# A change to a kernel

A Trainium2 kernel in Tile for eight cores. Each change is traced through the code before it is run; then its result is given, and at the end why.

## The inputs

From the reference program:

~~~python
D_MODEL = 1024
BATCH = 1
SEQ = 256
DEPTH = 1
GRID_W = 64
CTX_LEN = 256
MIX_WIDTH = D_MODEL // 2
HEAD_DIM = 64
GQA_HEADS = MIX_WIDTH // HEAD_DIM
GQA_KV_HEADS = GQA_HEADS // 4
NA_HEADS = MIX_WIDTH // HEAD_DIM
NA_WIN_ROWS = 8
NA_WIN_COLS = 16
FOURIER_WIDTH = MIX_WIDTH
FOURIER_GROUPS = 4
FOURIER_GROUP_DIM = FOURIER_WIDTH // FOURIER_GROUPS
CONV_WIDTH = MIX_WIDTH
CONV_KERNEL = 31
N_BRANCHES = 4
N_EXPERTS = 16
N_EXPERT_GROUPS = 4
EXPERTS_PER_GROUP = N_EXPERTS // N_EXPERT_GROUPS
TOP_K = 2
EXPERT_FF = D_MODEL // 2
Q_BLOCK = 128
ROPE_THETA = 10000.0
EPS = 1e-6
ATTN_SCALE = HEAD_DIM ** -0.5
GQA_Q_WIDTH = GQA_HEADS * HEAD_DIM
GQA_KV_WIDTH = GQA_KV_HEADS * HEAD_DIM
NA_WIDTH = NA_HEADS * HEAD_DIM
PROJ_SIZES = (GQA_Q_WIDTH, GQA_KV_WIDTH, GQA_KV_WIDTH, NA_WIDTH, NA_WIDTH, NA_WIDTH,
              FOURIER_WIDTH, 2 * CONV_WIDTH, N_BRANCHES * D_MODEL)
PROJ_SPLITS = tuple(int(v) for v in np.cumsum(PROJ_SIZES)[:-1])
def setup_float32(seed: int = 0) -> dict:
    key = jax.random.key(0)
    ks = jax.random.split(key, 22)
    D = D_MODEL
    def nrm(k, shape, std):
        return jax.random.normal(k, shape, jnp.float32) * std
    return {
        "x": nrm(ks[0], (BATCH, SEQ, D), 1.0),
        "c": nrm(ks[1], (BATCH, D), 1.0),
        "ctx": nrm(ks[2], (BATCH, CTX_LEN, D), 1.0),
        "c_ctx": nrm(ks[3], (D,), 1.0),
        "w_mod": nrm(ks[4], (DEPTH, D, 6 * D), 0.5 * D ** -0.5),
        "b_mod": nrm(ks[5], (DEPTH, 6 * D), 0.02),
        "norm1_g": 1.0 + nrm(ks[6], (DEPTH, D), 0.02),
        "norm2_g": 1.0 + nrm(ks[7], (DEPTH, D), 0.02),
        "w_in": nrm(ks[8], (DEPTH, D, IN_WIDTH), D ** -0.5),
        "q_norm_g": 1.0 + nrm(ks[9], (DEPTH, HEAD_DIM), 0.02),
        "k_norm_g": 1.0 + nrm(ks[10], (DEPTH, HEAD_DIM), 0.02),
        "na_rpb": nrm(ks[11], (DEPTH, NA_HEADS, 2 * NA_WIN_ROWS - 1, 2 * NA_WIN_COLS - 1), 0.02),
        "conv_w": nrm(ks[12], (DEPTH, CONV_KERNEL, CONV_WIDTH), CONV_KERNEL ** -0.5),
        "conv_b": nrm(ks[13], (DEPTH, CONV_WIDTH), 0.01),
        "conv_norm_g": 1.0 + nrm(ks[14], (DEPTH, CONV_WIDTH), 0.02),
        "w_branch": nrm(ks[15], (DEPTH, N_BRANCHES, MIX_WIDTH, D), MIX_WIDTH ** -0.5),
        "w_out": nrm(ks[16], (DEPTH, D, D), D ** -0.5),
        "w_router": nrm(ks[17], (D, N_EXPERTS), D ** -0.5),
        "router_bias": nrm(ks[18], (N_EXPERTS,), 0.01),
        "w_expert_gu": nrm(ks[19], (DEPTH, N_EXPERTS, D, 2 * EXPERT_FF), D ** -0.5),
        "w_expert_down": nrm(ks[20], (DEPTH, N_EXPERTS, EXPERT_FF, D), EXPERT_FF ** -0.5),
        "final_norm_g": 1.0 + nrm(ks[21], (D,), 0.02),
    }
def setup_float32(seed=0):
    import zlib
    import numpy as np
    out = dict(_drawn_inputs(seed))
    spreads = {}
    factors = {'norm1_g': 5.516,
     'q_norm_g': 5.938,
     'k_norm_g': 8.0,
     'na_rpb': 64.0,
     'conv_b': 28.343,
     'conv_norm_g': 38.879,
     'final_norm_g': 7.511,
     'norm2_g': 7.797,
     'router_bias': 3.606}
    for name, (base, spread) in spreads.items():
        noise = np.random.default_rng([zlib.crc32(name.encode()), seed]).standard_normal(out[name].shape)
        drawn = base * np.exp(spread * noise) if base else spread * noise
        out[name] = __import__('jax').numpy.asarray(drawn.astype(out[name].dtype))
    for name, factor in factors.items():
        out[name] = (out[name] * factor).astype(out[name].dtype)
    return out
def setup_inputs():
    return {k: jnp.asarray(v).astype(jnp.bfloat16) for k, v in setup_float32(0).items()}
~~~

## The kernel

This version passes the check below. Parts that the changes do not touch are left out, as marked.

~~~python
import numpy as np
import ml_dtypes
from concourse import mybir
import concourse.bass as bass
BF = mybir.dt.bfloat16
F32 = mybir.dt.float32
A = mybir.AluOpType
F = mybir.ActivationFunctionType
X = mybir.AxisListType.X
G8 = [list(range(8))]
W8 = ("core_a", "core_b", "hbm")
EPS = 1e-6
NEG = -1e30
def input_shard_spec():
    return {
        "x": (None, W8, None),
        "ctx": (None, W8, None),
        "c": (None, W8),
        "c_ctx": (W8,),
        "w_mod": (None, W8, None),
        "na_rpb": (None, W8, None, None),
        "conv_w": (None, None, W8),
        "conv_b": (None, W8),
        "conv_norm_g": (None, W8),
        "w_branch": (None, None, None, W8),
        "w_expert_gu": (None, W8, None, None),
        "w_expert_down": (None, W8, None, None),
    }
def _consts():
    bf = ml_dtypes.bfloat16
    c = {}
    i64 = np.eye(64)
    dup = np.block([[i64, i64], [i64, i64]])
    rev = np.zeros((128, 128))
    for a in range(2):
        for q in range(64):
            rev[a * 64 + q, a * 64 + 63 - q] = 1.0
    c["cb"] = np.concatenate([np.eye(128), rev, dup, np.ones((128, 128))], 1).astype(bf)
    t = np.arange(256)
    inv = 10000.0 ** (-np.arange(16, dtype=np.float64) / 16)
    ang = np.concatenate([(t // 64)[:, None] * inv, (t % 64)[:, None] * inv], -1)
    cos, sin = np.cos(ang), np.sin(ang)
    cd = np.repeat(cos, 2, axis=1)
    sd = np.stack([-sin, sin], -1).reshape(256, 64)
    rope = np.stack([cd, sd], 1).reshape(2, 128, 2, 64).transpose(1, 0, 2, 3).reshape(128, 256).astype(np.float32)
    th = 2 * np.pi * ((t[:, None] * t[None, :]) % 256) / 256
    cs = np.concatenate([np.cos(th)[:, 0:129], np.sin(th)[:, 0:129]], 1)
    c["dftl"] = cs.reshape(2, 128, 258).transpose(1, 0, 2).reshape(128, 516).astype(np.float32)
    d = np.arange(128)
    td = 2 * np.pi * ((d[:, None] * d[None, :]) % 128) / 128
    sc = 1.0 / np.sqrt(256 * 128)
    hv = []
    for h in range(2):
        cc = np.cos(td)[:, h * 64:h * 64 + 64] * sc
        ss = -np.sin(td)[:, h * 64:h * 64 + 64] * sc
        hv.append(np.concatenate([cc, cc, ss, ss], 1))
    c["dftd"] = np.concatenate(hv, 0).astype(np.float32)
    m = np.full((64, 64), NEG)
    for q in range(64):
        s = min(max(q - 8, 0), 48)
        m[63 - q, s:s + 16] = 0.0
    c["fcs"] = np.concatenate([rope, np.concatenate([m, m], 0)], 1).astype(np.float32)
    return c
def kernel(tc, ins, outs):
    nc = tc.nc
    V, S, P, T, SP = nc.vector, nc.scalar, nc.gpsimd, nc.tensor, nc.sync
    K = {k: nc.inline_tensor(v, name="k_" + k) for k, v in _consts().items()}
    pid = nc.sync.partition_id()
    ET = mybir.EngineType
    with tc.sbuf_pool(name="sb", bufs=1) as sb, tc.psum_pool(name="ps", bufs=8) as pp, \
            tc.manual_schedule(engines={ET.PE, ET.SP, ET.Pool, ET.DVE, ET.Activation}):
        n_ = [0]
        TAGS = {}
        for grp in (["wgu0", "OR"], ["YY", "wgu1"], ["wm2", "wd1"], ["wq", "wd0"], ["hr1", "wo0"], ["HT00", "msd"],
                    ["xn", "gt"], ["dftl", "act"], ["junk", "f1s"], ["Pb00", "u"], ["Pb01", "uhl"],
                    ["Pb10", "x1"], ["Pb11", "h2"], ["QK0", "xo"], ["QK1", "x2"], ["QK2", "gd"], ["QK3", "gb"],
                    ["PT0", "ob"], ["hf0", "zt"], ["hf1", "zth"], ["zs", "zy"], ["hs00", "h2b"], ["hs01", "h2l"],
                    ["GC", "zb0"], ["dftd", "xT"], ["GS", "yfn"], ["QB0", "gz0"], ["QB1", "gz1"], ["QB2", "gz2"], ["QB3", "gz3"]):
            for g in grp:
                TAGS[g] = "T_" + grp[0]
        def st(shape, dt=F32, name=None):
            n_[0] += 1
            name = name or f"t{n_[0]}"
            if name in TAGS:
                return sb.tile(shape, dt, name=name, tag=TAGS[name])
            return sb.tile(shape, dt, name=name)
        def pt(shape, dt=F32):
            n_[0] += 1
            return pp.tile(shape, dt, name=f"p{n_[0]}", tag="ps")
        def bc(ap, pos, shape):
            return ap.unsqueeze(pos).to_broadcast(shape)
        def after(dst, src):
            P.tensor_copy(dst, src)
        cf = st([128, 2], BF, "cf")
        SP.dma_start(out=cf[:, 0:1], in_=ins["c"].rearrange("o p -> p o"))
        P.dma_start(out=cf[:, 1:2], in_=ins["c_ctx"][:].unsqueeze(1))
        wm1 = st([128, 2048], BF, "wm1")
        SP.dma_start(out=wm1[:], in_=ins["w_mod"][0, :, 0:2048])
        xs = st([64, 1024], BF, "xs")
        S.dma_start(out=xs[0:32, :], in_=ins["x"][0])
        S.dma_start(out=xs[32:64, :], in_=ins["ctx"][0])
        cb = st([128, 512], BF, "cb")
        identb, revb, dupb, onesb = (cb[:, i * 128:(i + 1) * 128] for i in range(4))
        va = st([64, 128], BF, "va")
        SP.dma_start(out=va[0:48, :], in_=ins["b_mod"][0].rearrange("(r f) -> r f", f=128))
        for i, nm in enumerate(["norm1_g", "norm2_g"]):
            SP.dma_start(out=va[48 + 8 * i:56 + 8 * i, :], in_=ins[nm][0].rearrange("(r f) -> r f", f=128))
        SP.dma_start(out=cb[:, 0:128], in_=K["cb"][:, 0:128])
        win = ins["w_in"][0].rearrange("(k p) f -> p k f", p=128)
        wq = st([128, 8, 6, 64], BF, "wq")
        wab = st([128, 8, 256], BF, "wab")
        SP.dma_start(out=wq[:, :, 0, :], in_=win[:, :, bass.ds(pid * 64, 64)])
        for i in range(2):
            SP.dma_start(out=wq[:, :, 2 + 2 * i, :], in_=win[:, :, bass.ds((pid // 4) * 64 + (512 + 128 * i), 64)])
        for i in range(3):
            SP.dma_start(out=wq[:, :, 1 + 2 * i, :], in_=win[:, :, bass.ds(pid * 64 + (768 + 512 * i), 64)])
        fcs = st([128, 320], F32, "fcs")
        gqk = st([128, 2, 64], BF, "gqk")
# ... lines 119 to 123 left out
        V.memset(epst[:], EPS)
        dmy = st([128, 4], F32, "dmy")
        S.activation(dmy[:, 0:1], epst[:], F.Tanh)
        onesf = st([128, 128], F32, "onesf")
        V.memset(onesf[:], 1.0)
# ... lines 129 to 131 left out
        V.memset(jk[:], 0.0)
        def warm(n, dst=None):
            jp = pt([128, 512])
            for _ in range(n):
                T.matmul(jp[:], jk[:, 0:128], jk[:], start=True, stop=True)
        warm(6)
        Zh = st([128, 288], BF, "Zh")
        Zl = st([128, 288], BF, "Zl")
        V.memset(Zh[:], 0.0)
        V.memset(Zl[:], 0.0)
        mr = st([128, 8, 32], F32, "mr")
        hr = [[st([128, 8, 8, 32], BF, f"hr0{l}") for l in range(2)]]
        hr1 = st([128, 2, 8, 8, 32], BF, "hr1")
        hr.append([hr1[:, 0], hr1[:, 1]])
        zqr = st([128, 8, 2], F32, "zqr")
        mr2 = st([128, 8, 32], F32, "mr2")
        YY = st([128, 4, 8, 256], BF, "YY")
        ur = st([128, 8, 32], F32, "ur")
        HM = st([128, 2, 8, 4, 32], BF, "HM")
        GR = st([128, 8, 64], BF, "GR")
        mrv = st([128, 2048], BF, "mrv")
        outs1 = [mr[:], hr[0][0][:], hr[0][1][:], hr1[:], zqr[:], mr2[:], YY[:], ur[:], HM[:], GR[:], mrv[:]]
        with tc.collective(replica_groups=G8, shared_outs=outs1, sems=19) as cc:
            sem = list(cc.sems)
            def allgather(dst, src, i):
                cc.remote_dma_broadcast_einops(dst, src, remote_sem=sem[i], repeat="R p f -> S p R f")
            def alltoall(dst, src, i):
                cc.remote_dma_broadcast_einops(dst, src, remote_sem=sem[i], rearrange="R p S f -> S p R f")
            cth = st([128, 2])
            S.activation(cth[:], cf[:], F.Tanh, scale=0.5)
            csil = st([128, 2])
            c4 = st([128, 2, 2], BF)
            V.scalar_tensor_tensor(out=c4[:, 0, :], in0=cth[:], scalar=1.0, in1=cf[:], op0=A.add, op1=A.mult)
            V.scalar_tensor_tensor(out=csil[:], in0=cth[:], scalar=1.0, in1=cf[:], op0=A.add, op1=A.mult)
            V.tensor_tensor(out=c4[:, 1, :], in0=csil[:], in1=c4[:, 0, :], op=A.subtract)
            c4f = c4[:].rearrange("p l s -> p (l s)")
            mp = pt([128, 16, 2, 2])
            for i in range(16):
                T.matmul(mp[:, i].rearrange("p l s -> p (l s)"), wm1[:, i * 128:(i + 1) * 128], c4f, start=True, stop=True)
            vps = pt([128, 64], BF)
            T.transpose(vps[:], va[:], identb[0:64, 0:64])
            warm(3)
            xn = st([64, 1024], F32, "xn")
            junk = st([64, 1024], BF, "junk")
# ... lines 176 to 178 left out
            m1 = st([128, 16, 2], F32, "m1")
            V.tensor_reduce(m1[:], mp[:].rearrange("p t l s -> p t s l"), axis=X, op=A.add)
            allgather(mr[:], m1[:].rearrange("p t s -> p (t s)"), 0)
            ms = st([64, 1])
            V.tensor_tensor(out=ms[:], in0=ssq[:, 0:1], in1=ssq[:, 1:2], op=A.add)
            V.tensor_scalar(ms[:], ms[:], 1.0 / 1024, EPS, op0=A.mult, op1=A.add)
            rs = st([64, 1])
            P.tensor_tensor(out=rs[:], in0=ms[:], in1=mhalf[0:64, 0:1], op=A.pow)
            identf = st([128, 128], F32, "identf")
            V.tensor_copy(identf[:], identb)
            vc = st([128, 64], F32, "vc")
            V.tensor_copy(vc[:], vps[:])
            bp1 = st([128, 48], F32, "bp1")
            V.tensor_copy(bp1[:], vc[:, 0:48])
            for k in (1, 4):
                V.tensor_scalar(bp1[:, 8 * k:8 * k + 8], vc[:, 8 * k:8 * k + 8], 1.0, None, op0=A.add)
            V.tensor_scalar(xn[:, 0:576], xs[:, 0:576], rs[:], None, op0=A.mult)
            S.mul(xn[:, 576:1024], xs[:, 576:1024], rs[:])
            xnp = pt([128, 8, 2, 32])
            for k in range(8):
                T.transpose(xnp[:, k].rearrange("p s j -> p (s j)"), xn[:, k * 128:(k + 1) * 128], identf[0:64, 0:64])
            warm(8)
            cc.wait_inc(sem[0], 16, acquire=[mr[:]])
            mred = st([128, 16, 2], F32, "mred")
            V.tensor_reduce(mred[:].rearrange("p t s -> p (t s)"), mr[:].rearrange("p r f -> p f r"), axis=X, op=A.add)
            Am = st([128, 8, 2])
            V.scalar_tensor_tensor(out=Am[:], in0=mred[:, 8:16, :], scalar=0.5, in1=bc(bp1[:, 8:16], 2, [128, 8, 2]), op0=A.mult, op1=A.add)
            V.tensor_tensor(out=Am[:], in0=Am[:], in1=bc(vc[:, 48:56], 2, [128, 8, 2]), op=A.mult)
            Bm = st([128, 8, 2])
            V.scalar_tensor_tensor(out=Bm[:], in0=mred[:, 0:8, :], scalar=0.5, in1=bc(bp1[:, 0:8], 2, [128, 8, 2]), op0=A.mult, op1=A.add)
            for s in range(2):
                hf = st([128, 8, 32], F32, f"hf{s}")
# ... lines 211 to 219 left out
            HT = [[st([128, 16, 4, 32], BF, f"HT{s}{t}") for t in range(2)] for s in range(2)]
            def fill(s, l):
                for t in range(2):
                    V.tensor_copy(HT[s][t][:, 8 * l:8 * l + 8], hr[s][l][:, 4 * t:4 * t + 4].rearrange("p r k j -> p k r j"))
            def lhs(s, t, l, k):
                return HT[s][t][:, l * 8 + k].rearrange("p r j -> p (r j)")
            def proj(dst, w, s, t, ls):
                for l in ls:
                    for k in range(8):
                        T.matmul(dst, lhs(s, t, l, k), w(k), start=(l == 0 and k == 0), stop=(l == 1 and k == 7))
            cc.wait_inc(sem[1], 16, acquire=[hr[0][0][:]])
            fill(0, 0)
            Px = [pt([128, 384]) for _ in range(2)]
# ... lines 233 to 236 left out
            proj(Px[1][:], wqx, 0, 1, [0])
            cc.wait_inc(sem[2], 16, acquire=[hr[0][1][:]])
            SP.dma_start(out=fcs[:], in_=K["fcs"][:])
            SP.dma_start(out=gqk[:, 0, :], in_=ins["q_norm_g"][0].partition_broadcast(128))
# ... lines 241 to 261 left out
            GC = st([128, 2, 2, 64], F32, "GC")
            GS = st([128, 2, 2, 64], F32, "GS")
# ... lines 264 to 268 left out
            proj(Px[1][:], wqx, 0, 1, [1])
            cc.wait_inc(sem[3], 16, acquire=[hr[1][0][:]])
            fill(1, 0)
            cc.wait_inc(sem[4], 16, acquire=[hr[1][1][:]])
            fill(1, 1)
            wm2 = st([128, 4096], BF, "wm2")
# ... lines 275 to 286 left out
            VV = st([128, 4, 2, 132], BF, "VV")
            V.memset(VV[:, :, :, 64:65], 1.0)
            QK = [st([128, 4, 64], F32, f"QK{t}") for t in range(4)]
            QB = [st([128, 2, 5, 64], BF, f"QB{t}") for t in range(4)]
# ... lines 291 to 293 left out
            def take_v(t, vsrc):
                S.copy(VV[:, t, :, 0:64], vsrc)
                V.tensor_tensor(out=VV[:, t, :, 66:130], in0=vsrc, in1=VV[:, t, :, 0:64], op=A.subtract)
            def split(t):
                i0 = 0 if t < 2 else 1
                src = QK[t][:].rearrange("p (i h) c -> p h i c", h=2)[:, :, i0:2]
                hi = QB[t][:, :, 0:4:2][:, :, i0:2]
                lo = QB[t][:, :, 1::3][:, :, i0:2]
                V.tensor_copy(hi, src)
                V.tensor_tensor(out=lo, in0=src, in1=hi, op=A.subtract)
                S.copy(QB[t][:, :, 3], QB[t][:, :, 2])
            def qk_transposes(t):
                ts = slice(t * 128, t * 128 + 128)
                for h in range(2):
                    if t < 2:
                        T.transpose(qtp[:, h, ts], QB[t][:, h, 0:2].rearrange("p a c -> p (a c)"), identb)
                    T.transpose(khp[:, h, ts], QB[t][:, h, 2:4].rearrange("p a c -> p (a c)"), identb)
                    T.transpose(klp[:, h, ts], QB[t][:, h, 4], identb)
# ... lines 312 to 360 left out
            def proj_a(t):
                pa = pt([128, 256])
                proj(pa[:], wqa, 0, t, [0, 1])
                return pa
            def glu(pa):
                th = st([128, 64])
                S.activation(th[:], pa[:, 64:128], F.Tanh, scale=0.5)
                z = st([128, 2, 64])
                V.scalar_tensor_tensor(out=z[:], in0=bc(th[:], 1, [128, 2, 64]), scalar=1.0, in1=bc(pa[:, 0:64], 1, [128, 2, 64]), op0=A.add, op1=A.mult)
                S.copy(fu[:, len(z2)], pa[:, 128:256])
                z2.append(z)
# ... lines 372 to 397 left out
            def scores(hd, t):
# ... lines 399 to 409 left out
                return sp_
            def softmax(hd, t, sp_):
                nm = st([128, 1])
                V.reduce_max(nm[:], sp_[:], axis=X, negate=True)
                Pb[hd, t] = st([128, 512], BF, f"Pb{hd}{t}")
                S.activation(Pb[hd, t][:], sp_[:], F.Exp, bias=nm[:])
# ... lines 416 to 440 left out
            def load_wo(h, c):
                SP.dma_start(out=wo[h][:, c:c + 2], in_=ins["w_out"][0].rearrange("(k p) d -> p k d", p=128)[:, 4 * h + c:4 * h + c + 2])
# ... lines 443 to 450 left out
            gps = {}
            def gate(n, l):
                if l == 0 and n % 2 == 0:
                    gps[n // 2] = pt([128, 2, 256])
                gp = gps[n // 2]
                for k in range(8):
                    T.matmul(gp[:, n % 2].rearrange("p (r j) -> p r j", r=8), wg[:, k, n], hr[0][l][:, :, k, :], start=(l == 0 and k == 0), stop=(l == 1 and k == 7))
                if l == 1 and n % 2 == 1:
                    S.activation(gt[:, n - 1:n + 1], gp[:], F.Tanh, scale=0.5)
            zps = {}
            def zmul(n):
                zps[n] = pt([128, 256])
                for r in range(8):
                    T.matmul(zps[n][:], wb[:, n, r], YY[:, n, r], start=(r == 0), stop=(r == 7))
            def gated(n):
                w = st([128, 256], F32, f"gz{n}")
                V.scalar_tensor_tensor(out=w[:], in0=gt[:, n], scalar=1.0, in1=zps[n][:], op0=A.add, op1=A.mult)
                return w
            PTs = [st([128, 4, 256], BF, f"PT{hd}") for hd in range(2)]
            def ptrans(hd, t):
                pT = pt([128, 4, 128], BF)
                for k in range(4):
                    T.transpose(pT[:, k], Pb[hd, t][:, k * 128:k * 128 + 128], identb)
                (V.tensor_copy if t == 0 else S.copy)(PTs[hd][:, :, t * 128:t * 128 + 128], pT[:])
            yy = {}
            def pv(hd, t):
                yp = pt([128, 66])
                for k in range(4):
                    pk = PTs[hd][:, k, t * 128:t * 128 + 128]
                    T.matmul(yp[:, 0:65], pk, VV[:, k, hd, 0:65], start=(k == 0), stop=False)
                    T.matmul(yp[:, 0:64], pk, VV[:, k, hd, 66:130], start=False, stop=(k == 3))
                rd = st([128, 1])
                V.reciprocal(rd[:], yp[:, 64:65])
                yy[hd, t] = st([128, 2, 64], BF)
                S.mul(yy[hd, t][:, 0], yp[:, 0:64], rd[:])
                return yp, rd
            def pv_lo(hd, t, yp, rd):
                V.scalar_tensor_tensor(out=yy[hd, t][:, 1], in0=yp[:, 0:64], scalar=rd[:], in1=yy[hd, t][:, 0], op0=A.mult, op1=A.subtract)
# ... lines 489 to 491 left out
            f1s = st([128, 258], F32, "f1s")
            S.copy(f1s[:], f1[:])
            gate(2, 0)
            gate(2, 1)
            zq = pt([128, 2])
            for t in range(2):
                T.matmul(zq[:, t:t + 1], zsb[:, t * 128:t * 128 + 128], onesb[:, 0:1], start=True, stop=True)
            zqs = st([128, 2], F32, "zqs")
            V.tensor_copy(zqs[:], zq[:])
            allgather(zqr[:], zqs[:], 5)
            after(wo[0][0:1, 2, 0:1], zqs[0:1, 0:1])
            load_wo(0, 2)
            load_wo(1, 0)
            load_wo(1, 2)
            ptrans(0, 0)
            ptrans(0, 1)
            cc.wait_inc(sem[5], 16, acquire=[zqr[:]])
            zss = st([128, 2])
            V.tensor_reduce(zss[:], zqr[:].rearrange("p r f -> p f r"), axis=X, op=A.add)
            V.tensor_scalar(zss[:], zss[:], 1.0 / 512, EPS, op0=A.mult, op1=A.add)
            zr = st([128, 2])
            P.tensor_tensor(out=zr[:], in0=zss[:], in1=mhalf[:, 0:2], op=A.pow)
            def emit_y(n, src):
                y = st([128, 256], BF, f"y{n}")
                V.tensor_copy(y[:], src)
                V.tensor_tensor(out=y[64:128, :], in0=src[64:128], in1=y[64:128, :], op=A.subtract)
                allgather(YY[:, n], y[:], 7 + n)
            f2 = pt([128, 2, 129])
            for i in range(2):
                T.matmul(f2[:, i], dftd[:, i * 128:i * 128 + 128], f1s[:, i * 129:i * 129 + 129], start=True, stop=True)
            fq = st([128, 129])
            S.copy(fq[:], f2[:, 1])
            yfn = st([128, 256], F32, "yfn")
            V.tensor_tensor(out=yfn[:, 0:129], in0=f2[:, 0], in1=fq[:], op=A.add)
            up = yfn[:, 129:256]
            down_ = bass.AP(up.tensor, up.offset + 126, [list(up.ap[0]), [-1, 127]])
            V.tensor_tensor(out=down_, in0=f2[:, 0, 1:128], in1=fq[:, 1:128], op=A.subtract)
            zrh = st([128, 2], BF)
            V.tensor_copy(zrh[:], zr[:])
            zrl = st([128, 2])
            V.tensor_tensor(out=zrl[:], in0=zr[:], in1=zrh[:], op=A.subtract)
            dzs = st([128, 2, 2, 128], BF, "dzs")
            for t in range(2):
                for l, zz in enumerate((zr, zrl)):
                    V.tensor_scalar(dzs[:, t, l], identb, zz[:, t:t + 1], None, op0=A.mult)
            emit_y(2, yfn[:])
            wr = st([128, 8, 16], BF, "wr")
            SP.dma_start(out=wr[:], in_=ins["w_router"].rearrange("(k p) e -> p k e", p=128))
            rbias = st([32, 16], BF, "rbias")
            SP.dma_start(out=rbias[:], in_=ins["router_bias"][:].partition_broadcast(32))
            ptrans(1, 0)
            ptrans(1, 1)
            gate(3, 0)
            zrb = pt([128, 256])
            for t in range(2):
                for l in range(2):
                    T.matmul(zrb[:, t * 128:t * 128 + 128], onesb, dzs[:, t, l], start=(l == 0), stop=(l == 1))
            zt = st([128, 256], F32, "zt")
            V.scalar_tensor_tensor(out=zt[:], in0=zb[:], scalar=vcb[:, 9:10], in1=zrb[:], op0=A.mult, op1=A.mult)
            zth = st([128, 256], F32, "zth")
            S.activation(zth[:], zt[:], F.Tanh, scale=0.5)
            zy = st([128, 256], F32, "zy")
            V.scalar_tensor_tensor(out=zy[:], in0=zth[:], scalar=1.0, in1=zt[:], op0=A.add, op1=A.mult)
            pvs = {}
            for hd in range(2):
                for t in range(2):
                    pvs[hd, t] = pv(hd, t)
            for hd in range(2):
                for t in range(2):
                    pv_lo(hd, t, *pvs[hd, t])
            V.tensor_scalar(zy[:], zy[:], 0.5, None, op0=A.mult)
            emit_y(3, zy[:])
            gate(3, 1)
            gate(0, 0)
            gate(0, 1)
            yT = [pt([128, 256], BF) for _ in range(2)]
            for hd in range(2):
                for t in range(2):
                    T.transpose(yT[hd][:, t * 128:t * 128 + 128], yy[hd, t][:].rearrange("p a b -> p (a b)"), identb)
                y = st([128, 256], BF, f"y{hd}")
                V.tensor_copy(y[:], yT[hd][:])
                allgather(YY[:, hd], y[:], 7 + hd)
            mp2 = pt([128, 32, 4])
            for i in range(32):
                T.matmul(mp2[:, i], wm2[:, i * 128:(i + 1) * 128], c4f, start=True, stop=True)
            m2 = st([128, 32], F32, "m2")
            V.tensor_reduce(m2[:], mp2[:].rearrange("p t (l s) -> p t s l", s=2)[:, :, 0, :], axis=X, op=A.add)
            allgather(mr2[:], m2[:], 6)
            wgu = [st([128, 8, 1024], BF, f"wgu{e}") for e in range(2)]
            wd = [st([128, 4, 1024], BF, f"wd{e}") for e in range(2)]
            def load_gu(e, h):
                SP.dma_start(out=wgu[e][:, 4 * h:4 * h + 4], in_=ins["w_expert_gu"][0, e].rearrange("(k p) d -> p k d", p=128)[:, 4 * h:4 * h + 4])
            def load_d(e):
                SP.dma_start(out=wd[e][:], in_=ins["w_expert_down"][0, e].rearrange("(k p) d -> p k d", p=128))
            after(wgu[0][0:1, 0, 0:1], m2[0:1, 0:1])
            load_gu(0, 0)
            for l in range(2):
                gate(1, l)
            xtp = pt([128, 8, 32], BF)
            for k in range(8):
                T.transpose(xtp[:, k], xs[0:32, k * 128:(k + 1) * 128], identb[0:32, 0:32])
            xT = st([128, 8, 32], F32, "xT")
            S.copy(xT[:], xtp[:])
            S.activation(dmy[:, 1:2], gt[:, 1, 0:1], F.Sqrt, scale=0.0)
            cc.wait_inc(sem[9], 16, acquire=[YY[:, 2]])
            zmul(2)
            uacc = gated(2)
            cc.wait_inc(sem[10], 16, acquire=[YY[:, 3]])
            zmul(3)
            g0z = gated(3)
            V.tensor_tensor(out=uacc[:], in0=uacc[:], in1=g0z[:], op=A.add)
            cc.wait_inc(sem[7], 16, acquire=[YY[:, 0]])
            zmul(0)
            g0z = gated(0)
            V.tensor_tensor(out=uacc[:], in0=uacc[:], in1=g0z[:], op=A.add)
            cc.wait_inc(sem[8], 16, acquire=[YY[:, 1]])
            cc.wait_inc(sem[6], 16, acquire=[mr2[:]])
            zmul(1)
            g1z = gated(1)
# ... lines 611 to 622 left out
            V.tensor_tensor(out=A2[:], in0=md[:, 16:24], in1=vc[:, 56:64], op=A.mult)
            cc.wait_inc(sem[11], 16, acquire=[ur[:]])
            uhl = st([128, 8, 2, 32], BF, "uhl")
            V.tensor_copy(uhl[:, 0:4, 0], ur[:, 0:4])
# ... lines 627 to 634 left out
            def x1_part(m, l):
                V.scalar_tensor_tensor(out=x1[:, m], in0=yo[m][:, l], scalar=g1c[:, m:m + 1], in1=(xT if l else x1)[:, m], op0=A.mult, op1=A.add)
                if l == 0:
                    S.activation(q[:, m], x1[:, m], F.Square)
# ... lines 639 to 660 left out
            for h in range(2):
# ... lines 662 to 664 left out
                allgather(HM[:, h].rearrange("p r k j -> p r (k j)"), h2b[:, kk].rearrange("p k j -> p (k j)"), (12, 16)[h])
            V.tensor_tensor(out=h2[:], in0=h2[:], in1=bc(sh2c, 2, [128, 8, 32]), op=A.add)
            h2l = st([128, 8, 32], BF, "h2l")
            V.tensor_tensor(out=h2l[:], in0=h2[:], in1=h2b[:], op=A.subtract)
# ... lines 669 to 673 left out
            se = st([32, 16])
            V.tensor_scalar(se[:], lp[:], -80.0, None, op0=A.max)
            S.activation(se[:], se[:], F.Exp, scale=-1.0)
            V.tensor_scalar(se[:], se[:], 1.0, None, op0=A.add)
            V.reciprocal(sc[:], se[:])
            sel = st([32, 4, 4])
# ... lines 680 to 693 left out
            BIG = 1e30
# ... lines 695 to 702 left out
            V.tensor_scalar(pen[:], gm[:, 0:4], BIG, -BIG, op0=A.not_equal, op1=A.mult)
            selm = st([32, 4, 4])
            V.tensor_tensor(out=selm[:], in0=sel[:], in1=bc(pen[:], 2, [32, 4, 4]), op=A.add)
            sf = selm[:].rearrange("p a b -> p (a b)")
            t8 = st([32, 8])
            V.max(out=t8[:], in_=sf)
            r8b = st([32, 8])
            V.memset(r8b[:], 3e38)
            V.tensor_copy(r8b[:, 0:2], t8[:, 0:2])
            em = st([32, 16])
            V.match_replace(out=em[:], in_to_replace=r8b[:], in_values=sf, imm_value=BIG)
            gw = st([32, 16])
            gsum = st([32, 1])
            V.scalar_tensor_tensor(out=gw[:], in0=em[:], scalar=BIG, in1=sc[:], op0=A.is_equal, op1=A.mult)
            V.tensor_reduce(gsum[:], gw[:], axis=X, op=A.add)
            gr = st([32, 1])
            V.reciprocal(gr[:], gsum[:])
            V.tensor_scalar(gw[:], gw[:], gr[:], None, op0=A.mult)
            gd = st([32, 16, 32], BF, "gd")
            V.tensor_tensor(out=gd[:], in0=bc(identf[0:32, 0:32], 1, [32, 16, 32]), in1=bc(gw[:], 2, [32, 16, 32]), op=A.mult)
            warm(3)
            cc.wait_inc(sem[12], 16, acquire=[HM[:, 0]])
            act = st([128, 8, 256], BF, "act")
            abs_ = {}
            def gu(e, i, halves=(0, 1)):
                if 0 in halves:
                    abs_[e, i] = pt([128, 2, 256])
                ab = abs_[e, i]
                order = [(h, 4 * kh + k) for kh in halves for h in range(2) for k in range(4)] if len(halves) == 1 else [(h, k) for h in range(2) for k in range(8)]
                for h, k in order:
                    st_ = k == 0 and (h == 0 or len(halves) == 2)
                    T.matmul(ab[:, h].rearrange("p (r j) -> p r j", r=8), wgu[e][:, k, h * 512 + i * 128:h * 512 + i * 128 + 128], HM[:, k // 4, :, k % 4, :], start=st_, stop=(k == 7 and (h == 1 or len(halves) == 2)))
            def gact(e, i):
                ab = abs_[e, i]
                gate = GR[:, :, e * 32:e * 32 + 32]
                sg = sb.tile([128, 256], F32, name="sg", bufs=2)
                S.activation(sg[:], ab[:, 0], F.Tanh, scale=0.5)
                t1 = sb.tile([128, 256], F32, name="ta", bufs=2)
                V.scalar_tensor_tensor(out=t1[:], in0=sg[:], scalar=1.0, in1=ab[:, 0], op0=A.add, op1=A.mult)
                t2 = sb.tile([128, 256], F32, name="tb", bufs=2)
                V.tensor_tensor(out=t2[:].rearrange("p (r j) -> p r j", r=8), in0=ab[:, 1].rearrange("p (r j) -> p r j", r=8), in1=gate, op=A.mult)
                V.tensor_tensor(out=act[:, e * 4 + i], in0=t1[:], in1=t2[:], op=A.mult)
            for i in range(3):
                gu(0, i, (0,))
            cc.wait_inc(sem[16], 16, acquire=[HM[:, 1]])
            after(wgu[1][0:1, 0, 0:1], HM[0:1, 1, 0, 0, 0:1])
            load_gu(1, 0)
            load_gu(1, 1)
            for i in range(3):
                gu(0, i, (1,))
            gbp = pt([128, 512])
            T.matmul(gbp[:], onesb[0:32, :], gd[:].rearrange("p a b -> p (a b)"), start=True, stop=True)
            gb = st([128, 8, 64], BF, "gb")
            S.mul(gb[:].rearrange("p a b -> p (a b)"), gbp[:], 0.5)
            alltoall(GR[:], gb[:], 13)
            cc.wait_inc(sem[13], 16, acquire=[GR[:]])
            after(wd[0][0:1, 0, 0:1], GR[0:1, 0, 0:1])
            load_d(0)
            load_d(1)
            gu(0, 3)
            for i in range(4):
                gact(0, i)
            for i in range(4):
                gu(1, i)
                gact(1, i)
            S.activation(dmy[:, 3:4], abs_[1, 3][:, 0, 0:1], F.Sqrt, scale=0.0)
            msd = st([128, 2048], BF, "msd")
            parts = [(0, 4), (4, 7), (7, 8)]
            msp, mrp = ([t[:, a * 256:b * 256].rearrange("p (r f) -> p r f", r=8) for a, b in parts] for t in (msd, mrv))
            dps = {}
            def down(m, js):
                if m not in dps:
                    dps[m] = pt([128, 256])
                for j in js:
                    T.matmul(dps[m][:], wd[j // 4][:, j % 4, m * 128:m * 128 + 128], act[:, j], start=(j == 0), stop=(j == 7))
            for m in range(3):
                down(m, range(7))
            for m in range(8):
                down(m, [7] if m < 3 else range(8))
                src = dps[m][:].rearrange("p (r j) -> p r j", r=8)
                pi = 0 if m < 4 else 1 if m < 7 else 2
                o = (m - parts[pi][0]) * 32
                dst = msp[pi][:, :, o:o + 32]
                if m % 2 == 1:
                    S.mul(dst, src, g2c[:, m:m + 1])
                else:
                    V.tensor_scalar(dst, src, g2c[:, m:m + 1], None, op0=A.mult)
                if m + 1 == parts[pi][1]:
                    alltoall(mrp[pi], msp[pi], (14, 15, 18)[pi])
            cc.wait_inc(sem[14], 16, acquire=[mrp[0]])
            mo = [pt([128, 32 * (b - a)]) for a, b in parts]
            x2 = st([128, 8, 32], F32, "x2")
            q = st([128, 8, 32])
            xo = st([128, 8, 32], BF, "xo")
            op_ = [pt([32, 512], BF) for _ in range(2)]
            qp = pt([32, 1])
            def merge(h):
                hs_ = slice(*parts[h])
                for r in range(8):
                    T.matmul(mo[h][:], identb, mrp[h][:, r], start=(r == 0), stop=(r == 7))
                V.tensor_tensor(out=x2[:, hs_], in0=mo[h][:].rearrange("p (m j) -> p m j", j=32), in1=x1[:, hs_], op=A.add)
                S.activation(q[:, hs_], x2[:, hs_], F.Square)
                V.tensor_tensor(out=xo[:, hs_], in0=x2[:, hs_], in1=bc(vcb[:, hs_], 2, [128, parts[h][1] - parts[h][0], 32]), op=A.mult)
            def turn(h):
                for m in range(*parts[h]):
                    T.transpose(op_[m // 4][:, m % 4 * 128:m % 4 * 128 + 128], xo[:, m], identb)
            def qsum(h):
                for m in range(*parts[h]):
                    T.matmul(qp[:], q[:, m], onesf[:, 0:1], start=(m == 0), stop=(m == 7))
            merge(0)
            warm(1)
            cc.wait_inc(sem[15], 16, acquire=[mrp[1]])
            merge(1)
            turn(0)
            qsum(0)
            cc.wait_inc(sem[18], 16, acquire=[mrp[2]])
            merge(2)
            turn(1)
# ... lines 821 to 823 left out
        OR = st([32, 2, 8, 512], BF, "OR")
        with tc.collective(replica_groups=G8, shared_outs=[OR[:]], sems=2) as cc:
            sr = st([32, 1])
            S.activation(sr[:], qp[:], F.Sqrt, bias=epst[0:32], scale=1.0 / 1024)
            rf = st([32, 1])
            V.reciprocal(rf[:], sr[:])
            ob = st([32, 1024], BF, "ob")
            S.mul(ob[:, 0:512], op_[0][:], rf[:])
            V.tensor_scalar(ob[:, 512:1024], op_[1][:], rf[:], None, op0=A.mult)
            for h in (1, 0):
                cc.remote_dma_broadcast_einops(OR[:, h], ob[:, h * 512:h * 512 + 512], remote_sem=cc.sems[h], repeat="R p f -> S p R f")
            for h, eng in ((1, SP), (0, S)):
                cc.wait_inc(cc.sems[h], 16, acquire=[OR[:, h]])
                eng.dma_start(out=outs[0][0].rearrange("(r j) d -> j r d", j=32)[:, :, h * 512:h * 512 + 512], in_=OR[:, h])
~~~

## The check

Each version is built for the chip and then run in the instruction-level simulator with its race detector on. The run must end, and the outputs must be finite and agree with the reference within bounds. A version can fail by a data race, a semaphore race, a deadlock, NaN or inf, wrong values, a read of memory that it has not written, or a refusal by the build. The simulator fills memory that was never written with NaN and refuses most reads of bytes that still belong to an earlier tile. Tile gives a tile its slot at its first write; tiles of one tag take their slots in the order in which the code first writes them, while other ready work may be reordered; a deadlock over slots is found when the kernel is built.

## Change 1, to the kernel above

~~~diff
--- before.py
+++ after.py
@@ -43,6 +43,11 @@
     cd = np.repeat(cos, 2, axis=1)
     sd = np.stack([-sin, sin], -1).reshape(256, 64)
     rope = np.stack([cd, sd], 1).reshape(2, 128, 2, 64).transpose(1, 0, 2, 3).reshape(128, 256).astype(np.float32)
+    bl = np.zeros((8, 32, 128))
+    for r in range(8):
+        bl[r, :, 32 * (r % 4):32 * (r % 4) + 32] = np.eye(32)
+    c["blk"] = bl.reshape(256, 128).astype(np.float32)
+    c["slot"] = np.concatenate([np.triu(np.ones((128, 128)), 1), np.tile(np.arange(256) - 256, (128, 1))], 1).astype(bf)
     th = 2 * np.pi * ((t[:, None] * t[None, :]) % 256) / 256
     cs = np.concatenate([np.cos(th)[:, 0:129], np.sin(th)[:, 0:129]], 1)
     c["dftl"] = cs.reshape(2, 128, 258).transpose(1, 0, 2).reshape(128, 516).astype(np.float32)
@@ -75,7 +80,8 @@
                     ["xn", "gt"], ["dftl", "act"], ["junk", "f1s"], ["Pb00", "u"], ["Pb01", "uhl"],
                     ["Pb10", "x1"], ["Pb11", "h2"], ["QK0", "xo"], ["QK1", "x2"], ["QK2", "gd"], ["QK3", "gb"],
                     ["PT0", "ob"], ["hf0", "zt"], ["hf1", "zth"], ["zs", "zy"], ["hs00", "h2b"], ["hs01", "h2l"],
-                    ["GC", "zb0"], ["dftd", "xT"], ["GS", "yfn"], ["QB0", "gz0"], ["QB1", "gz1"], ["QB2", "gz2"], ["QB3", "gz3"]):
+                    ["GC", "zb0"], ["dftd", "xT"], ["GS", "yfn"], ["QB0", "gz0"], ["QB1", "gz1"], ["QB2", "gz2"], ["QB3", "gz3"],
+                    ["wg", "wgx"], ["wb", "wbx"], ["wab", "wax"], ["HT01", "selx"]):
             for g in grp:
                 TAGS[g] = "T_" + grp[0]
         def st(shape, dt=F32, name=None):
@@ -148,10 +154,11 @@
         YY = st([128, 4, 8, 256], BF, "YY")
         ur = st([128, 8, 32], F32, "ur")
         HM = st([128, 2, 8, 4, 32], BF, "HM")
-        GR = st([128, 8, 64], BF, "GR")
+        GR = st([128, 8, 32], BF, "GR")
+        GT = st([128, 8, 1], F32, "GT")
         mrv = st([128, 2048], BF, "mrv")
-        outs1 = [mr[:], hr[0][0][:], hr[0][1][:], hr1[:], zqr[:], mr2[:], YY[:], ur[:], HM[:], GR[:], mrv[:]]
-        with tc.collective(replica_groups=G8, shared_outs=outs1, sems=19) as cc:
+        outs1 = [mr[:], hr[0][0][:], hr[0][1][:], hr1[:], zqr[:], mr2[:], YY[:], ur[:], HM[:], GR[:], GT[:], mrv[:]]
+        with tc.collective(replica_groups=G8, shared_outs=outs1, sems=20) as cc:
             sem = list(cc.sems)
             def allgather(dst, src, i):
                 cc.remote_dma_broadcast_einops(dst, src, remote_sem=sem[i], repeat="R p f -> S p R f")
@@ -539,6 +546,11 @@
             SP.dma_start(out=wr[:], in_=ins["w_router"].rearrange("(k p) e -> p k e", p=128))
             rbias = st([32, 16], BF, "rbias")
             SP.dma_start(out=rbias[:], in_=ins["router_bias"][:].partition_broadcast(32))
+            blk = st([32, 128], F32, "blk")
+            SP.dma_start(out=blk[:], in_=K["blk"][bass.ds(pid * 32, 32), :])
+            slot = st([128, 384], BF, "slot")
+            SP.dma_start(out=slot[:], in_=K["slot"][:])
+            trib, slotb = slot[:, 0:128], slot[:, 128:384]
             ptrans(1, 0)
             ptrans(1, 1)
             gate(3, 0)
@@ -718,12 +730,25 @@
             gr = st([32, 1])
             V.reciprocal(gr[:], gsum[:])
             V.tensor_scalar(gw[:], gw[:], gr[:], None, op0=A.mult)
-            gd = st([32, 16, 32], BF, "gd")
-            V.tensor_tensor(out=gd[:], in0=bc(identf[0:32, 0:32], 1, [32, 16, 32]), in1=bc(gw[:], 2, [32, 16, 32]), op=A.mult)
+            gd = st([32, 8, 32], BF, "gd")
+            V.tensor_tensor(out=gd[:], in0=bc(identf[0:32, 0:32], 1, [32, 8, 32]), in1=bc(gw[:, 0::2], 2, [32, 8, 32]), op=A.mult)
             warm(3)
             cc.wait_inc(sem[12], 16, acquire=[HM[:, 0]])
-            act = st([128, 8, 256], BF, "act")
+            act = st([128, 4, 256], BF, "act")
             abs_ = {}
+            wgx = st([128, 2, 8, 256], BF, "wgx")
+            HMc, HK = wgx[:, 0], wgx[:, 1].rearrange("p k (t c) -> p t k c", t=2)
+            wbx = st([128, 4096], BF, "wbx")
+            zadd = wbx[:, 0:2048].rearrange("p (m f) -> p m f", m=8)
+            HC = wbx[:, 2048:3072].rearrange("p (k f) -> p k f", k=8)
+            zs = wbx[:, 3072:4096]
+            selx = st([128, 2048], BF, "selx")
+            Sel, Selg = (selx[:, a * 256:a * 256 + 256].rearrange("p (t f) -> p t f", t=2) for a in (0, 1))
+            SelT = selx[:, 512:768]
+            act1 = selx[:, 768:1280].rearrange("p (i f) -> p i f", i=4)
+            act2 = selx[:, 1280:1792].rearrange("p (i f) -> p i f", i=4)
+            SelT2 = selx[:, 1792:2048]
+            P.memset(zadd, 0.0)
             def gu(e, i, halves=(0, 1)):
                 if 0 in halves:
                     abs_[e, i] = pt([128, 2, 256])
@@ -734,61 +759,148 @@
                     T.matmul(ab[:, h].rearrange("p (r j) -> p r j", r=8), wgu[e][:, k, h * 512 + i * 128:h * 512 + i * 128 + 128], HM[:, k // 4, :, k % 4, :], start=st_, stop=(k == 7 and (h == 1 or len(halves) == 2)))
             def gact(e, i):
                 ab = abs_[e, i]
-                gate = GR[:, :, e * 32:e * 32 + 32]
                 sg = sb.tile([128, 256], F32, name="sg", bufs=2)
                 S.activation(sg[:], ab[:, 0], F.Tanh, scale=0.5)
                 t1 = sb.tile([128, 256], F32, name="ta", bufs=2)
                 V.scalar_tensor_tensor(out=t1[:], in0=sg[:], scalar=1.0, in1=ab[:, 0], op0=A.add, op1=A.mult)
                 t2 = sb.tile([128, 256], F32, name="tb", bufs=2)
-                V.tensor_tensor(out=t2[:].rearrange("p (r j) -> p r j", r=8), in0=ab[:, 1].rearrange("p (r j) -> p r j", r=8), in1=gate, op=A.mult)
-                V.tensor_tensor(out=act[:, e * 4 + i], in0=t1[:], in1=t2[:], op=A.mult)
+                V.tensor_tensor(out=t2[:].rearrange("p (r j) -> p r j", r=8), in0=ab[:, 1].rearrange("p (r j) -> p r j", r=8), in1=GR[:], op=A.mult)
+                V.tensor_tensor(out=act[:, i], in0=t1[:], in1=t2[:], op=A.mult)
+            def pick(dst, sel_, h):
+                hp_ = pt([128, 4, 128])
+                for k in range(4):
+                    for t in range(2):
+                        T.matmul(hp_[:, k], HK[:, t, 4 * h + k], sel_[:, t], start=(t == 0), stop=(t == 1))
+                (S.copy if h == 0 else V.tensor_copy)(dst[:, 4 * h:4 * h + 4], hp_[:])
+            def gu1(i, hc):
+                ab = pt([128, 2, 128])
+                for h in range(2):
+                    for k in range(8):
+                        T.matmul(ab[:, h], wgu[1][:, k, h * 512 + i * 128:h * 512 + i * 128 + 128], hc[:, k], start=(k == 0), stop=(k == 7))
+                return ab
+            def gact1(ab, dst):
+                sg = sb.tile([128, 128], F32, name="sg1", bufs=2)
+                S.activation(sg[:], ab[:, 0], F.Tanh, scale=0.5)
+                t1 = sb.tile([128, 128], F32, name="ta1", bufs=2)
+                V.scalar_tensor_tensor(out=t1[:], in0=sg[:], scalar=1.0, in1=ab[:, 0], op0=A.add, op1=A.mult)
+                V.tensor_tensor(out=dst, in0=t1[:], in1=ab[:, 1], op=A.mult)
+            def selmat(c):
+                for t in range(2):
+                    V.tensor_scalar(Sel[:, t], slotb[:, c * 128:c * 128 + 128], pm[:, t:t + 1], None, op0=A.is_equal)
+            def selmat_g(c, dst):
+                for t in range(2):
+                    V.tensor_scalar(Selg[:, t], Sel[:, t], gt2[:, t:t + 1], None, op0=A.mult)
+                sp_ = pt([128, 256], BF)
+                for t in range(2):
+                    T.transpose(sp_[:, t * 128:t * 128 + 128], Selg[:, t], identb)
+                S.copy(dst, sp_[:])
+            def zdown(h, a1, dst):
+                zp = pt([128, 512])
+                for j in range(4):
+                    T.matmul(zp[:], a1[:, j], wd[1][:, j, h * 512:h * 512 + 512], start=(j == 0), stop=(j == 3))
+                S.copy(dst[:, h * 512:h * 512 + 512], zp[:])
+            for h in range(2):
+                if h:
+                    cc.wait_inc(sem[16], 16, acquire=[HM[:, 1]])
+                    after(wgu[1][0:1, 0, 0:1], HM[0:1, 1, 0, 0, 0:1])
+                    load_gu(1, 0)
+                    load_gu(1, 1)
+                    load_d(0)
+                    load_d(1)
+                S.copy(HMc[:, 4 * h:4 * h + 4].rearrange("p k (r j) -> p k r j", r=8), HM[:, h].rearrange("p r k j -> p k r j"))
             for i in range(3):
                 gu(0, i, (0,))
-            cc.wait_inc(sem[16], 16, acquire=[HM[:, 1]])
-            after(wgu[1][0:1, 0, 0:1], HM[0:1, 1, 0, 0, 0:1])
-            load_gu(1, 0)
-            load_gu(1, 1)
-            for i in range(3):
-                gu(0, i, (1,))
-            gbp = pt([128, 512])
+            for t in range(2):
+                tp = pt([128, 8, 128], BF)
+                for k in range(8):
+                    T.transpose(tp[:, k], HMc[:, k, t * 128:t * 128 + 128], identb)
+                if t == 0:
+                    S.copy(HK[:, 0], tp[:])
+                else:
+                    tp1 = tp
+            gp = pt([128, 8])
+            T.matmul(gp[:], blk[:], gw[:, 1::2], start=True, stop=True)
+            gps = st([128, 8, 1])
+            V.tensor_scalar(gps[:, :, 0], gp[:], 0.5, None, op0=A.mult)
+            alltoall(GT[:], gps[:], 19)
+            V.tensor_copy(HK[:, 1], tp1[:])
+            gu(0, 0, (1,))
+            gbp = pt([128, 256])
             T.matmul(gbp[:], onesb[0:32, :], gd[:].rearrange("p a b -> p (a b)"), start=True, stop=True)
-            gb = st([128, 8, 64], BF, "gb")
+            gb = st([128, 8, 32], BF, "gb")
             S.mul(gb[:].rearrange("p a b -> p (a b)"), gbp[:], 0.5)
             alltoall(GR[:], gb[:], 13)
+            gu(0, 1, (1,))
+            cc.wait_inc(sem[19], 16, acquire=[GT[:]])
+            gt2 = st([128, 2])
+            V.tensor_reduce(gt2[:], GT[:].rearrange("p (t a) o -> p t (a o)", t=2), axis=X, op=A.add)
+            rA = st([128, 2], BF)
+            V.tensor_scalar(rA[:], gt2[:], 0.0, None, op0=A.is_gt)
+            pos = pt([128, 3])
+            T.matmul(pos[:, 0:2], trib, rA[:], start=True, stop=False)
+            for col in (1, 2):
+                T.matmul(pos[:, col:col + 1], onesb, rA[:, 0:1], start=False, stop=False)
+            T.matmul(pos[:, 2:3], onesb, rA[:, 1:2], start=False, stop=True)
+            pm = st([128, 2])
+            V.scalar_tensor_tensor(out=pm[:], in0=rA[:], scalar=-256.0, in1=pos[:, 0:2], op0=A.mult, op1=A.add)
+            selmat(0)
+            ci = st([1, 1], mybir.dt.int32, "ci")
+            V.tensor_copy(ci[:], pos[0:1, 2:3])
+            gu(0, 2, (1,))
+            for h in range(2):
+                pick(HC, Sel, h)
             cc.wait_inc(sem[13], 16, acquire=[GR[:]])
-            after(wd[0][0:1, 0, 0:1], GR[0:1, 0, 0:1])
-            load_d(0)
-            load_d(1)
             gu(0, 3)
+            selmat_g(0, SelT)
             for i in range(4):
                 gact(0, i)
             for i in range(4):
-                gu(1, i)
-                gact(1, i)
-            S.activation(dmy[:, 3:4], abs_[1, 3][:, 0, 0:1], F.Sqrt, scale=0.0)
+                gact1(gu1(i, HC), act1[:, i])
+            cr = nc.values_load(ci[:], engines=[ET.PE, ET.DVE, ET.Activation, ET.Pool, ET.SP], min_val=0, max_val=256)
+            with tc.If(cr > 128):
+                wax = st([128, 2048], BF, "wax")
+                HC2 = wax[:, 0:1024].rearrange("p (k f) -> p k f", k=8)
+                zs2 = wax[:, 1024:2048]
+                selmat(1)
+                selmat_g(1, SelT2)
+                for h in range(2):
+                    pick(HC2, Sel, h)
+                for i in range(4):
+                    gact1(gu1(i, HC2), act2[:, i])
+                for h in range(2):
+                    zdown(h, act2, zs2)
+                for m in range(8):
+                    zp = pt([128, 256])
+                    T.matmul(zp[:], zs2[:, m * 128:m * 128 + 128], SelT2, start=True, stop=True)
+                    V.tensor_scalar(zadd[:, m], zp[:], g2c[:, m:m + 1], None, op0=A.mult)
+            S.activation(dmy[:, 3:4], act1[:, 3, 0:1], F.Sqrt, scale=0.0)
             msd = st([128, 2048], BF, "msd")
             parts = [(0, 4), (4, 7), (7, 8)]
             msp, mrp = ([t[:, a * 256:b * 256].rearrange("p (r f) -> p r f", r=8) for a, b in parts] for t in (msd, mrv))
             dps = {}
-            def down(m, js):
-                if m not in dps:
-                    dps[m] = pt([128, 256])
-                for j in js:
-                    T.matmul(dps[m][:], wd[j // 4][:, j % 4, m * 128:m * 128 + 128], act[:, j], start=(j == 0), stop=(j == 7))
-            for m in range(3):
-                down(m, range(7))
-            for m in range(8):
-                down(m, [7] if m < 3 else range(8))
+            def down(m):
+                dps[m] = pt([128, 256])
+                for j in range(4):
+                    T.matmul(dps[m][:], wd[0][:, j, m * 128:m * 128 + 128], act[:, j], start=(j == 0), stop=False)
+            def spread(m):
+                T.matmul(dps[m][:], zs[:, m * 128:m * 128 + 128], SelT, start=False, stop=True)
                 src = dps[m][:].rearrange("p (r j) -> p r j", r=8)
                 pi = 0 if m < 4 else 1 if m < 7 else 2
                 o = (m - parts[pi][0]) * 32
-                dst = msp[pi][:, :, o:o + 32]
-                if m % 2 == 1:
-                    S.mul(dst, src, g2c[:, m:m + 1])
-                else:
-                    V.tensor_scalar(dst, src, g2c[:, m:m + 1], None, op0=A.mult)
+                V.scalar_tensor_tensor(out=msp[pi][:, :, o:o + 32], in0=src, scalar=g2c[:, m:m + 1], in1=zadd[:, m].rearrange("p (r j) -> p r j", r=8), op0=A.mult, op1=A.add)
                 if m + 1 == parts[pi][1]:
                     alltoall(mrp[pi], msp[pi], (14, 15, 18)[pi])
+            down(0)
+            down(1)
+            for h in range(2):
+                zdown(h, act1, zs)
+            down(2)
+            spread(0)
+            spread(1)
+            for m in range(3, 8):
+                down(m)
+                spread(m - 1)
+            spread(7)
             cc.wait_inc(sem[14], 16, acquire=[mrp[0]])
             mo = [pt([128, 32 * (b - a)]) for a, b in parts]
             x2 = st([128, 8, 32], F32, "x2")
~~~

### Trace

1. The hunks in order.
- Constants: `blk` [256,128] F32 and `slot` [128,384] bf16.
- Tags: pairs wg/wgx, wb/wbx, wab/wax, HT01/selx.
- Shared outputs: `GR` shrinks to [128,8,32], `GT` [128,8,1] F32 joins, `sems=20`.
- Loads of `blk` (32 rows at `pid * 32`) and `slot` on SP.
- `gd` takes even columns of `gw`; `act` becomes [128,4,256]; views of wgx, wbx, selx; `P.memset(zadd, 0.0)`.
- Expert 1 becomes a gathered path: HMc, HK, GT on semaphore 19, `pos`, Sel, HC, act1, zs. `load_d` moves up, and a `tc.If(cr > 128)` handles the overflow.
- `down` covers expert 0 only, `spread` adds expert 1, and the evacuation adds `zadd`.

2. Slot numbers. `np.arange(256) - 256` gives -256 to -1, all exact in bf16. `np.triu(..., 1)` has a one at [k,m] for k < m, and a matmul computes lhsT.T @ rhs, so `trib` counts earlier chosen tokens. A chosen token gets `pm` = pos - 256; an unchosen one keeps pos >= 0 and matches no slot. First token -256, 128th -129, 129th -128: `slotb[:, 0:128]` ends at -129, so `selmat(0)` takes exactly 128. This is sound.

3. Are the written-bits in `pos` handled? `T.matmul(pos[:, 0:2], trib, rA[:], start=True, stop=False)` clears the bank's bits and sets columns 0 and 1. Column 1 then adds the total of block 0, as intended. Column 2 has clear bits, so its first matmul overwrites and its second adds. The Trainium skill's PSUM page states this rule for matmuls without first_mm, and says last_mm has no effect on hardware, so there the missing stop on columns 0 and 1 does not matter. `pv` already reads column 64 with no stop on it. Closed.

4. Gate routing. Experts are sharded in pairs, core S holding 2S and 2S+1. `gw[:, 0::2]` goes through GR to expert 2S, `gw[:, 1::2]` through GT to 2S+1. `blk` for core r puts its 32 tokens at partitions 32*(r%4), zeros elsewhere. Core 0 fills 0–31, core 3 fills 96–127, core 7 fills 96–127 with t=1. `V.tensor_reduce(gt2[:], GT[:].rearrange("p (t a) o -> p t (a o)", t=2)` sums four senders, of which at most one is nonzero. Token order t*128+p equals r*32+j, as in HMc. Scores are floored at exp(80), so a chosen gate stays above zero for `is_gt`.

5. Semaphores. Index 19 lies within `sems=20`. Each core sends GT, then GR, before its wait on 19, then waits on 13. No send depends on a later wait, so there is no cycle. The removed block held waits on 16 and 13; both survive, 16 before `HM[:, 1]` is copied and 13 before `gact` reads GR. The old `after(wd[0]...)` only delayed the load; wd0 and wd1 follow wq and wm2 by tag, whose readers were emitted long before.

6. Reused slots. wgx is 4096 bf16 elements, 8192 bytes; `wg[:, k, n]` is indexed over 8 chunks and 4 branches of 128 columns, the same size if its left-out allocation is plain. wbx is likewise 8192, and wax and selx 4096 match wab and HT01 at 4096. Readers of wg end with `gate(1, l)`, of wb with `zmul(1)`, of wab and HT01 with the projections, all before the first writes of the new tiles. Their st names for wg and wb are in left-out lines. New space is blk 512, slot 768, sg1 and ta1 2048, and small columns, against 2016 saved in act's slot and 512 in GR: small growth.

7. Is every selx and wbx view inside its range? SelT 512–768, act1 768–1280 (4×128), act2 1280–1792, SelT2 1792–2048; zadd 0–2048, HC 2048–3072, zs 3072–4096. They are disjoint. `zadd` is written by the memset before the If, so a skipped block leaves zeros and not NaN. `zs2`, `HC2`, `SelT2` are read only inside the block that writes them.

8. PSUM slots. Long-lived are abs_[0,0..2]. Then come two tp, gp, gbp, pos, and the pick tiles. Would hp_ need abs_[0,0]'s slot? A strict rotation would say so, and `gact(0, 0)` stands later. But in the passing code gps[1] stays open over zq, four pT, f2, zrb and then pv, eight later tiles, with `gate(3, 1)` after them; a strict rotation would have stuck there. Slots come from whichever is free. At pick: three abs_, possibly pos, and two hp_, at most six or so. Later: four abs_, sp_, and gu1 tiles as gacts release. At the end dps[0], dps[1], two zp, dps[2] make five. Closed.

9. Groups sharing a bank. `pick` finishes t=0,1 for k before k+1 starts; `gu1` finishes h=0 before h=1. A later start clears bits and not data, so finished columns stand. `spread` uses start=False on dps[m] in its own bank, after `down(m)` set all 256 columns. For m=0: down(0), down(1), zdown twice, down(2), spread(0); nothing else starts in that bank. In the loop, m=7 runs down(7), spread(6), then spread(7).

10. Arithmetic of expert 1. HK[:,t,k] is [token, feature], Sel[:,t] [token, slot], giving HC[feature, slot]. gact1 forms 2·silu(a)·b with no gate; gt2 carries 0.5·gate, applied through Selg and its transpose SelT[slot, token]. zdown gives [slot, d] and spread [d, token]; each token's sum has one nonzero term. Empty slots give zeros. One more bf16 rounding, in zs, is comparable with the existing ones. `g2c` multiplies the PSUM sum, and zadd already has g2c: correct.

11. Operand rules. `V.scalar_tensor_tensor` reads dps from PSUM and zadd from SBUF, one PSUM tensor. `gact1` has one PSUM input per instruction. P touches only SBUF (`P.memset`, `after`). The bf16 transpose outputs fill at most 8×128×2 = 2048 bytes, one bank, with unit step. `gps` is rebound from a dict to a tile; `gate` is not called after that.

12. The branch. `ci` is int32, copied from `pos[0:1, 2:3]`, the finished total; `values_load` gives it to all five engines. No remote transfer stands inside the If, so cores may branch differently. 512 picks over 16 experts average 32, so the block is likely skipped, yet its data flow is also right: selmat(1) rewrites Sel after pick and selmat_g(0) have read it, ordered by Tile. No PSUM accumulation is open across it.

13. Weighing. No fault was found. What remains are the build's view of a branch inside the collective and manual schedule, and the 4-byte remote pieces of GT, on which the Trainium skill states no prohibition. The riskiest new access is the read of `zadd` in `spread` when the branch is skipped; `P.memset(zadd, 0.0)` closes it. The forecast is a pass.

Verdict before the run: it passes the check (chance of passing: 77 in 100).

### Result

The version passed the check.

## Why change 1 passed

A near version deadlocked:

~~~text
concourse.bass_interp.DeadlockException: Deadlock detected!
 Core 2 deadlocked waiting for Sem113 (collective_12_88), sem=16 is_ge 32 in instruction I-3198
 Core 2 deadlocked waiting for Sem113 (collective_12_88), sem=16 is_ge 32 in instruction I-3199
~~~

From that version to this one:

~~~diff
--- before.py
+++ after.py
@@ -808,7 +808,4 @@
                     load_d(0)
                     load_d(1)
-                else:
-                    warm(3)
-                    cc.wait_inc(sem[12], 16, acquire=[HM[:, 0]])
                 S.copy(HMc[:, 4 * h:4 * h + 4].rearrange("p k (r j) -> p k r j", r=8), HM[:, h].rearrange("p r k j -> p k r j"))
             for i in range(3):
@@ -842,5 +839,6 @@
             pos = pt([128, 3])
             T.matmul(pos[:, 0:2], trib, rA[:], start=True, stop=False)
-            T.matmul(pos[:, 1:3], onesb, rA[:, 0:1].to_broadcast([128, 2]), start=False, stop=False)
+            for col in (1, 2):
+                T.matmul(pos[:, col:col + 1], onesb, rA[:, 0:1], start=False, stop=False)
             T.matmul(pos[:, 2:3], onesb, rA[:, 1:2], start=False, stop=True)
             pm = st([128, 2])
~~~

It holds because semaphore 12 is announced exactly once. The risky place is the new `for h in range(2)` loop, which copies both HM halves into HMc. Its `if h:` arm carries `cc.wait_inc(sem[16], 16, acquire=[HM[:, 1]])`. The half-0 wait, `cc.wait_inc(sem[12], 16, acquire=[HM[:, 0]])`, already stands after `warm(3)` and before `act`, so the loop needs none for h = 0.

The near version kept that line and added a second in an `else:` arm. By default `cc.wait_inc` executes nothing. It declares a further count of 16, and later accesses of the acquired buffer wait for the running total (settled rule on the tools). The allgather of `HM[:, 0]` is one push: 8 senders adding 2 each give 16. After the second declaration the total is 32, which no sender supplies.

The message shows this: `collective_12_88` with `sem=16 is_ge 32`. The blocked I-3198 and I-3199 are likely later users of HM, such as the `S.copy` into HMc; the message does not name them. Dropping the `else:` arm leaves one announcement for one broadcast. The other hunk, in `pos`, names no semaphore.

Elsewhere, `P.memset(zadd, 0.0)` gives `spread` defined bytes when the branch is skipped, and semaphore 19 has one alltoall and one wait.

The trace in hindsight. The forecast was right, but no step counted the announcements on semaphore 12. Step 5, the nearest, counted 16, 13 and 19.

Step 4 is false in "Scores are floored at exp(80)": `se` is at most exp(80) before 1 is added, so `sc` is floored near exp(-80), still above zero. Step 8 is false in "eight later tiles": zq, four pT, f2, zrb and four pv make eleven, which strengthens its argument. Step 10 is false in "each token's sum has one nonzero term": at most one, none for an unchosen token.

Step 5 is false in "The removed block held waits on 16 and 13": the diff leaves the line with the wait on 13 unchanged. Step 6 guessed at the left-out allocations of wg and wb. The pass settles step 13's doubts about building the branch and the 4-byte pieces in the simulator; on a chip, not run.

To carry over. When a change moves consumers of a collective's buffer into a new loop, count the `cc.wait_inc` declarations per semaphore against the increments that actually arrive: here one push brings 16, so one declaration of 16 is all it can meet.
